# A change to a kernel

A Trainium2 kernel in raw Bass. Each change is traced through the code before it is run; then its result is given, and at the end why.

## The inputs

From the reference program:

~~~python
D_MODEL = 1024
BATCH = 1
SEQ = 256
DEPTH = 1
HG_HEADS = 4
HG_DK = 128
HG_DV = 128
HG_KEY_WIDTH = HG_HEADS * HG_DK
HG_WIDTH = HG_HEADS * HG_DV
HG_CHUNK = 64
MB_HEADS = 8
MB_DH = 64
MB_WIDTH = MB_HEADS * MB_DH
MB_BLOCK = 256
MB_TOPK = 3
MB_QCHUNK = 16
REL_BUCKETS = 32
REL_MAX_DIST = 128
N_GROUPS = 4
EXPERTS_PER_GROUP = 8
N_EXPERTS = N_GROUPS * EXPERTS_PER_GROUP
TOP_K = 2
EXPERT_HIDDEN = 512
MOE_BLOCK = 128
DN_ALPHA = (2.0 * DEPTH) ** 0.25
DN_BETA = (8.0 * DEPTH) ** -0.25
NORM_EPS = 1e-5
IN_SIZES = (HG_KEY_WIDTH, HG_KEY_WIDTH, HG_WIDTH, HG_WIDTH, MB_WIDTH, MB_WIDTH, MB_WIDTH, D_MODEL, D_MODEL)
IN_COLS = sum(IN_SIZES)
DEPTH_2 = 2
FOX_HEADS = 8
FOX_HEAD_DIM = 64
DIFF_HEADS = 4
DIFF_HEAD_DIM = 64
DIFF_V_DIM = 2 * DIFF_HEAD_DIM
FOX_WIDTH = FOX_HEADS * FOX_HEAD_DIM
DIFF_WIDTH = DIFF_HEADS * DIFF_V_DIM
MIX_WIDTH = FOX_WIDTH + DIFF_WIDTH
D_FF = 2816
Q_BLOCK = 128
ROPE_THETA = 10000.0
FFN_RES_WEIGHT = 0.5
IN_COLS_2 = int(sum(IN_SPLITS))
def setup_inputs(seed=0):
    out = dict(first_inputs(seed))
    for name, value in second_inputs(seed + 1).items():
        if name != "x":
            out[name + "_2"] = value
    return out
def setup_inputs(seed=0):
    import zlib
    import numpy as np
    out = dict(_drawn_inputs(seed))
    spreads = {}
    factors = {'lb_logits': 3.875,
     'hg_norm_g': 2.798,
     'rel_bias': 3.114,
     'b_group': 4.058,
     'b_expert': 4.35,
     'ffn1_norm_2': 4.287,
     'lambda_q1_2': 4.528,
     'diff_subln_2': 17.005,
     'ffn2_norm_2': 5.815,
     'final_norm_2': 7.493,
     'mix_norm_2': 2.973,
     'lambda_q2_2': 3.714,
     'lambda_k2_2': 3.305}
    for name, (base, spread) in spreads.items():
        noise = np.random.default_rng([zlib.crc32(name.encode()), seed]).standard_normal(out[name].shape)
        drawn = base * np.exp(spread * noise) if base else spread * noise
        out[name] = __import__('jax').numpy.asarray(drawn.astype(out[name].dtype))
    for name, factor in factors.items():
        out[name] = (out[name] * factor).astype(out[name].dtype)
    return out
~~~

## The kernel

This version passes the check below. Parts that the changes do not touch are left out, as marked.

~~~python
import math
from contextlib import ExitStack
import numpy as np
import concourse.bass as bass
from concourse import mybir
F32 = mybir.dt.float32
F32R = mybir.dt.float32r
I32 = mybir.dt.int32
ALU = mybir.AluOpType
ACT = mybir.ActivationFunctionType
AX = mybir.AxisListType
P = 128
T = 256
TT = T // P
D = 1024
KB = D // P
# ... lines 17 to 20 left out
DH = 64
# ... lines 22 to 25 left out
EXPERTS = GROUPS * PER_GROUP
ROUTED = GROUPS + EXPERTS
TOP_K = 2
LAYERS = 2
D_FF = 2816
CHUNKS = D_FF // P
# ... lines 32 to 35 left out
SLOT = PER_SLOT * P
RING = 8
PLACES = (6, 7, 0, 1, 5)
HI_BUFS = 3
PART_A = 16
FIRST_RAW = 4
VCOLS = 256
V_SLOTS = 4
# ... lines 44 to 49 stand in the diff
PAIRED = 8
MIX_ORDER = ("d0", "d1", "v2", "d2", "d3", "f0", "f1", "v3", "f2", "f3", "v0", "v1")
# ... lines 52 to 64 left out
WINDOWS = T // WIN
GROUP = P // WIN
ASSIGNED = T * TOP_K
ROUTER_AT = 8 * P
FIRST_UNITS = 22
LAYER_UNITS = len(MIX_ORDER)
LOCAL = T
# ... lines 72 to 78 stand in the diff
LAYER_PARAMS = {"ffn1": 8, "mix": 8, "ffn2": 8, "subln": 1, "lam": 4}
ROWS = {"b_router": ROUTED}
def offsets(widths):
    at, out = 0, {}
# ... lines 83 to 105 left out
MOE_RING = (0, 1, 6, 7, 2, 3, 4, 5)
EXPERT_SETS = 3
ROUNDS = EXPERTS // EXPERT_SETS
LAST_EXPERTS = EXPERTS % EXPERT_SETS
FIRST_FULL = [len(range(i, FIRST_SLOTS, FIRST_RAW)) if i < FIRST_RAW else 1 for i in range(len(PLACES))]
THIRDS = 3
FIRST_UNREAD = 8
THIRD = SLOT // THIRDS
# ... lines 114 to 122 left out
    def mark(self, instruction):
        instruction.then_inc(self.sem, 1)
        self.n += 1
# ... lines 126 to 132 left out
def program(nc, x_in, first_w, moe_w, layer_w, consts_in, late_in, iota_in, params_in, rows_in, b_v_in, out):
    ctx = ExitStack()
    with ctx:
        def sb(name, shape, dt=F32):
            return ctx.enter_context(nc.sbuf_tensor(name, shape, dt))
        def overlaid(name, shape, before, parts, after):
            with nc.sbuf_tensor(name, shape, F32) as first:
# ... lines 140 to 147 left out
        def S(name):
            if name not in sems:
                sems[name] = ctx.enter_context(nc.semaphore(name))
            return sems[name]
        c_at, c_n = offsets(CONSTS)
        late_at, late_n = offsets(LATE)
        p_at, p_n = offsets(PARAMS)
# ... lines 155 to 157 left out
        params = sb("params", [P, p_n])
# ... lines 159 to 169 left out
        meta = sb("meta", [1, 2 * EXPERTS], I32)
# ... lines 171 to 212 left out
        AREA_SLOTS = EXPERT_SLOTS * SLOT
        iota, picked = area[:, AREA_SLOTS:AREA_SLOTS + WINDOWS * P], area[:, AREA_SLOTS + WINDOWS * P:AREA_SLOTS + 10 * P]\
            .rearrange("p (s n) -> p s n", s=2)
        after_sums = sq[:, :, :].rearrange("p k t -> p (k t)")
        share, picked_t, y = (after_sums[:, i * T:(i + 1) * T].rearrange("p (s n) -> p s n", s=2) for i in range(3))
        share_t = after_sums[:, 3 * T:4 * T]
        two = {n: after_sums[:, 4 * T + i * P:4 * T + (i + 1) * P] for i, n in enumerate(("sg", "hid", "hid_t"))}
        pick = after_sums[:, 6 * T:6 * T + TT * WIN].rearrange("p (j n) -> p j n", j=TT)
        router_g = probs_t[:, :, :, :].rearrange("p u j t -> p (u j t)")[:, 0:KB * ROUTED]\
            .rearrange("p (k n) -> p k n", k=KB)
        router_parts = probs_t[:, :, :, :].rearrange("p u j t -> p (u j t)")[:, KB * ROUTED:2 * KB * ROUTED]\
            .rearrange("p (k n) -> p k n", k=KB)
# ... lines 225 to 230 stand in the diff
        partner = h_t
        forget_masks = (h_t[:, 0:6, :].rearrange("p n t -> p (n t)").rearrange("p (h k) -> p h k", k=3 * P),
# ... lines 233 to 239 left out
        bank = ctx.enter_context(nc.psum_tensor("bank", [P, 8, 512], F32))
        ps = [bank[:, i, :] for i in range(8)]
# ... lines 242 to 244 left out
        def wide_hi(k):
            return lo_last[:, 0, (8 + k) * T:(9 + k) * T] if k < 4 else hid_own[:, k // 2 - 2, k % 2, :]
        def wide_lo(k):
            return lo_last[:, 0, k * T:(k + 1) * T]
# ... lines 249 to 252 left out
        def first_raw(n):
            return ring[:, PLACES[n % FIRST_RAW], :]
        def first_lo(n):
            place = PLACES[n % FIRST_RAW]
            return lo_first[:, place, :] if place < 2 else lo_last[:, place - 5, :]
        def first_hi(n):
            return w_hi[:, n % HI_BUFS, :]
        def first_split(n, third=THIRDS - 1):
            return THIRDS * n + third + 1 if n < 2 else n + 1 + 2 * (THIRDS - 1)
# ... lines 262 to 277 left out
        def const(name, parts=P):
            at, n = c_at[name]
            return consts[0:parts, at:at + n]
# ... lines 281 to 368 left out
        def settled(eng):
            eng.sem_inc(S("waits_passed"), 1)
        layer_full = [S(f"layer_full{i}") for i in range(len(PLACES))]
        pair_full = [S(f"pair_full{i}") for i in range(EXPERT_SETS * EXPERT_PAIRS)]
        third_landed = layer_full[0], layer_full[4], S("last_third_landed")
# ... lines 374 to 382 left out
        ones, ident = const("ones"), const("ident")
# ... lines 384 to 547 left out
                m = pool.tensor_scalar(x_t[:, k, :], x_t[:, k, :], param("ln1_b", k), None, ALU.add)
# ... lines 549 to 561 left out
        def _(pe):
# ... lines 563 to 570 left out
            def second_norm_sums():
# ... lines 572 to 596 left out
                pe.matmul(ps[6][:, 0:1], ones, bias_sum, start=True, stop=True).then_inc(S("sum_ready"), 1)
            def keep_clock(n, bank=3):
                for _ in range(n):
                    pe.matmul(half(bank, 0), ident, consts[:, 0:T], start=True, stop=True)
            def product(out_ap, a_hi, a_lo, b_hi, b_lo, start, stop, **flags):
                pe.matmul(out_ap, a_hi, b_hi, start=start, stop=False, **flags)
                pe.matmul(out_ap, a_hi, b_lo, start=False, stop=False, **flags)
                return pe.matmul(out_ap, a_lo, b_hi, start=False, stop=stop, **flags)
            def score(n):
# ... lines 606 to 609 left out
                for j in range(TT):
                    for unit in range(2):
                        rows_of = slice(DH * unit, DH * (unit + 1))
                        last = pe.matmul(ps[2 + unit][:, SEEN[j]], mq[rows_of, n, j * P:(j + 1) * P],
                                         mk[rows_of, n, 0:(j + 1) * P], start=True, stop=True)
                last.then_inc(S("score_done"), 1)
            def turn(n):
# ... lines 617 to 619 left out
                for unit in range(2):
                    for i in range(3):
                        last = pe.transpose(ps[6 + unit][:, i * P:(i + 1) * P],
                                            seen[:, 2 * (n % 2) + unit, i * P:(i + 1) * P], ident)
                last.then_inc(S("turned"), 1)
            def values(n):
# ... lines 626 to 631 left out
                for i in range(TT):
                    for unit in range(2):
                        at = 512 + (2 * n + unit) * DH
                        last = pe.matmul(ps[5][DH * unit:DH * (unit + 1), i * P:T], vtok[:, i, at:at + DH],
# ... lines 636 to 642 stand in the diff
                    last = pe.matmul(ps[4][WIN * h:WIN * (h + 1), 0:T], const("one_row")[:, WIN - 1 - d:2 * WIN - 1 - d],
                                     band_p[:, d % 2, h, :], start=d == 0, stop=d == SUB - 1)
                last.then_inc(S("band_done"), 1)
            def turn_band():
                pe.wait_ge(S("band_rows_ready"), 1)
                for j in range(TT):
                    last = pe.transpose(ps[4][:, j * P:(j + 1) * P], band_rows[:, j * P:(j + 1) * P], ident)
                last.then_inc(S("band_turned"), 1)
            def level(m):
# ... lines 652 to 657 left out
                for h in range(HG_HEADS):
                    if m == 3:
                        last = pe.matmul(ps[7][:, h * P:(h + 1) * P], k_hg[:, h, 0:P], q_hg[:, h, P:T],
                                         start=True, stop=True)
                    for j in range(TT if m < 3 else 0):
                        late_t = q_hg[:, h, j * P:(j + 1) * P].rearrange("p (c two l) -> p c two l", two=2, l=n)[:, :, 1, :]
                        at = (2 * h + j) * (P // 2)
                        last = pe.matmul(ps[(2, 3, 6)[m]][:, at:at + P // 2].rearrange("p (c l) -> p c l", l=n),
                                         k_hg[:, h, j * P:(j + 1) * P], late_t, start=True, stop=True)
                last.then_inc(S("level_done"), 1)
            def hg_out():
# ... lines 669 to 671 left out
                for h in range(HG_HEADS):
# ... lines 673 to 675 left out
                    last = pe.matmul(ps[bank][:, h % 2 * T + P:(h % 2 + 1) * T], vtok[:, 1, h * P:(h + 1) * P],
                                     hg_scores[:, h, 2, :], start=False, stop=True, skip_group_check=True)
                last.then_inc(S("hg_o_ready"), 1)
# ... lines 679 to 691 left out
            def quarter(u, n):
# ... lines 693 to 728 left out
                elif u == 21:
                    hg_factors()
            def column_block(u, side, i, out_ap):
                n, at = slot_of_block(i), i % 3 * KB
                if i == 0:
                    pe.wait_ge(S("band_p_zero"), 1)
# ... lines 735 to 756 stand in the diff
                        m.then_inc(S("proj_done"), 1)
                    if k % 4 == 3:
                        quarter(u, 2 * side + k // 4)
            def value_block(u, i):
                n = V_FIRST + i
                pe.wait_ge(S("lo_a_ready"), first_split(n))
                for j in range(TT):
                    tokens = slice(j * P, (j + 1) * P)
# ... lines 765 to 823 left out
            for j in range(2, KB):
# ... lines 825 to 830 left out
                if j % 2:
                    last.then_inc(S("wide_done"), 1)
                elif j == 6:
                    last.then_inc(S("slot_used"), 1)
# ... lines 835 to 842 left out
            pe.matmul(half(0, 0), ones, x_t[:, KB - 1, :], start=False, stop=True).then_inc(S("sum_ready"), 1)
# ... lines 844 to 868 left out
            for j in range(TT):
                for k in range(KB):
# ... lines 871 to 893 stand in the diff
                    for g in range(GROUP):
                        rows_of = slice(WIN * g, WIN * (g + 1))
                        m = pe.matmul(half(4 + g, side), y[rows_of, side, :], share_t[rows_of, :],
# ... lines 897 to 902 stand in the diff
                    if at % SLOT < D:
                        pe.wait_ge(S("last_slot_full"), 16)
                elif at % (2 * SLOT) < D:
# ... lines 906 to 968 stand in the diff
                expert(ROUNDS, held, held == LAST_EXPERTS - 1)
            pe.wait_ge(S("moe_done"), 1)
            combine(False, "wide_done")
            second_norm_sums()
            def norm_sum(value):
                pe.wait_ge(S("sq_summed"), value - 1)
                pe.matmul(half(norm_bank(value), 0), ones, sq[:, 0, :], start=True, stop=True).then_inc(S("sum_ready"), 1)
# ... lines 976 to 978 left out
            def block_ready(value, k):
                pe.wait_ge(S("h_ready"), FIRST_H + KB * (value - 1) + k + 1)
            def last_sums(p):
                pe.wait_ge(S("sq_ready"), PAIRS * (1 + 3 * LAYERS) + p + 1)
                for k in (2 * p, 2 * p + 1):
                    if k == KB - 1:
                        pe.wait_ge(S("sq_ready"), PAIRS * (2 + 3 * LAYERS) + 1)
# ... lines 986 to 1216 left out
        def _(act):
            own = Chain(act, S("act_own"))
            def root(name, value, out_ap, in_ap, told):
                act.wait_ge(S(name), value)
                act.activation(out_ap, in_ap, ACT.Sqrt).then_inc(S(told), 1)
# ... lines 1222 to 1235 left out
            def copy_turned(n):
                act.wait_ge(S("turned"), n + 1)
                if n:
                    act.wait_ge(S("o_ready"), n)
# ... lines 1240 to 1262 stand in the diff
            def copy_band():
                act.wait_ge(S("band_done"), SUB)
                act.copy(band_rows, ps[4][:, 0:T]).then_inc(S("band_rows_ready"), 1)
# ... lines 1266 to 1393 left out
            second = routing[:, 960:960 + TT]
            act.activation(second, second, ACT.Exp).then_inc(S("second_exp"), 1)
            act.wait_ge(S("factor_spread"), 2)
            act.copy(stat[:, 1, :], ps[1][:, T:2 * T]).then_inc(S("router_in"), 1)
            act.wait_ge(S("x_tok_done"), 1)
            for j in range(TT):
                for i in range(2):
# ... lines 1401 to 1427 stand in the diff
                    return
                act.wait_ge(layer_full[q % len(PLACES)], 16 * (FIRST_FULL[q % len(PLACES)] + q // len(PLACES) + 1))
# ... lines 1430 to 1432 left out
                act.copy(hi_of(q)[:, cols], ring[:, PLACES[q % len(PLACES)], cols]).then_inc(S("hi_a_ready"), 1)
            def hi_b(q):
                if has_b(q) and q < LAYERS * LAYER_SLOTS:
                    cols = b_part(q)
                    act.copy(hi_of(q)[:, cols], ring[:, PLACES[q % len(PLACES)], cols]).then_inc(S("hi_b_ready"), 1)
# ... lines 1438 to 1640 left out
        def _(dve):
            own = Chain(dve, S("dve_own"))
            tt, ts, stt = dve.tensor_tensor, dve.tensor_scalar, dve.scalar_tensor_tensor
            def over(a, n, where=1):
                v = a.unsqueeze(where)
                return v.to_broadcast([*v.shape[:where], n, *v.shape[where + 1:]])
            def scores_in(n):
# ... lines 1648 to 1651 left out
                first = 2 * (n % 2)
# ... lines 1653 to 1660 left out
                ts(small[:, first:first + 2, 1, :], small[:, first:first + 2, 0, :], -1.0, None, ALU.mult)\
                    .then_inc(S("negmax_ready"), 1)
            def reciprocals(n):
                dve.wait_ge(S("exp_ready"), n + 1)
                first = 2 * (n % 2)
                dve.reciprocal(small[:, first:first + 2, 3, :], small[:, first:first + 2, 2, :])\
                    .then_inc(S("recip_ready"), 1)
# ... lines 1668 to 1680 stand in the diff
                tt(first_lo(n)[:, cols], first_raw(n)[:, cols], first_hi(n)[:, cols].bitcast(F32), ALU.subtract)\
                    .then_inc(S("lo_a_ready"), 1)
            def update(value, p, x_by, by, banks=(4, 5, 6, 7)):
                dve.wait_ge(S("wide_done"), wide_before(value) + p + 1)
                xb, pb = x_t[:, 2 * p:2 * p + 2, :], halves(banks[p])
                if by == 1.0:
                    m = stt(xb, xb, x_by, pb, ALU.mult, ALU.add)
# ... lines 1688 to 1711 left out
            def last_update(at, k):
# ... lines 1713 to 1715 left out
                stt(x_t[:, k, :], ps[to][:, T:2 * T], 0.5, x_t[:, k, :], ALU.mult, ALU.add).then_inc(S("x_updates"), 1)
            def rms_factor(value):
                dve.wait_ge(S("sum_ready"), 4 + value)
                ts(stat[:, 1, :], half_of(norm_bank(value)), 1.0 / D, EPS, ALU.mult, ALU.add).then_inc(S("var_ready"), 1)
# ... lines 1720 to 1762 left out
            def second_norm():
# ... lines 1764 to 1766 left out
                for p in range(PAIRS):
                    pair = x_t[:, 2 * p:2 * p + 2, :]
                    stt(pair, over(ps[0][:, 0:T], 2), -1.0 / D, pair, ALU.mult, ALU.add).then_inc(S("centred"), 1)
# ... lines 1770 to 1775 left out
                ts(r_tok[:], ps[1][:, 0:TT], 1.0 / D, EPS, ALU.mult, ALU.add).then_inc(S("var_ready"), 1)
# ... lines 1777 to 1789 left out
            def first_factor():
# ... lines 1791 to 1793 left out
                own(stt(stat[:, 1, :], half_of(5), 2.0, stat[:, 1, :], ALU.mult, ALU.add))
# ... lines 1795 to 1798 left out
            def residual_scaled(p):
                pair = x_t[:, 2 * p:2 * p + 2, :]
# ... lines 1801 to 1809 stand in the diff
            tt(lbs[:, 4:8], l0, lbs[:, 0:4], ALU.subtract)
            tt(lbs[:, 8:12], l1, lbs[:, 0:4], ALU.subtract).then_inc(S("lb_shifted"), 1)
            ts(negb, param("b_in", 4, 4), -1.0, None, ALU.mult)
            at = p_at["layers"][0] + l_at["ffn1"][0]
            tt(negb_tile[:, 4:12], param("ln2_b", 0, KB), params[:, at:at + KB], ALU.mult)
# ... lines 1815 to 1823 left out
            ts(lbs[:, 20:24], param("b_in", 12, 4), DH ** -0.5, None, ALU.mult).then_inc(S("lb_ready"), 1)
# ... lines 1825 to 2040 left out
            top1, top2, den, w1, w2 = (routing[:, a:a + TT] for a in (616, 618, 620, 622, 624))
            second = routing[:, 960:960 + TT]
            assigned = table(0, EXPERTS)
# ... lines 2044 to 2056 left out
            tt(shifted, lg, over(gmax, GROUPS, 2), ALU.subtract).then_inc(S("group_shifted"), 1)
# ... lines 2058 to 2066 left out
            tt(second, top2, top1, ALU.subtract).then_inc(S("second_shifted"), 1)
            first_of(masked, top2, const("rev_expert"), keyed, e2)
            tt(assigned, e1, e2, ALU.add).then_inc(S("assigned_ready"), 1)
            dve.wait_ge(S("group_exp"), 1)
            own(dve.tensor_reduce(gsum, shifted, AX.X, ALU.add))
            own(dve.reciprocal(pgrp, gsum))
            dve.wait_ge(S("second_exp"), 1)
            own(ts(den, second, 1.0, None, ALU.add))
# ... lines 2075 to 2130 stand in the diff
            def layer_constants(layer):
                for i in range(2):
# ... lines 2133 to 2135 left out
                tt(lams[:, 5:6], gain(layer, "subln", 0), lam_init(layer, 1), ALU.mult)
            def swiglu(layer, f):
# ... lines 2138 to 2146 left out
                for c in range(CHUNKS):
# ... lines 2148 to 2150 left out
                    both, sg, hid = gate_pair[:, n % 2], gate_pair[:, n % 2, 0, :], gate_pair[:, n % 2, 1, :]
                    tt(both, bank[:, first_bank:first_bank + 2, 0:T], both, ALU.add).then_inc(S("halves_summed"), 1)
                    dve.wait_ge(S("halves_summed"), n + 1)
                    tt(sg, sg, stat[:, 3, :], ALU.mult).then_inc(S("gate_scaled"), 1)
# ... lines 2155 to 2165 left out
                    tt(hid_lo, hid, hid_hi.bitcast(F32), ALU.subtract).then_inc(S("hid_made"), 1)
# ... lines 2167 to 2357 left out
            for p in range(PAIRS):
                pair = h_t[:, 2 * p:2 * p + 2, :]
                tt(pair, pair, over(ps[0][:, T:2 * T], 2), ALU.mult).then_inc(S("h_made"), 1)
def constant_tables():
    idx = np.arange(P)
# ... lines 2363 to 2371 left out
    band = (np.arange(SUB)[None, None, :] == (idx % SUB)[:, None, None] + np.arange(SUB)[None, :, None])
    init = [0.8 - 0.6 * math.exp(-0.3 * n) for n in range(LAYERS)]
    tables = {
        "ident": np.eye(P), "ones": np.ones((P, P)), "tri": idx[:, None] <= idx[None, :],
        "tri_strict": idx[:, None] < idx[None, :], "band": band.reshape(P, -1),
        "blk": (idx // SUB)[:, None] == np.arange(P // SUB)[None, :],
        "one_row": np.tile(np.arange(2 * WIN - 1) == WIN - 1, (P, 1)),
# ... lines 2379 to 2385 stand in the diff
    angle = np.concatenate([t.astype(np.float32)[:, None] * inv[None, :]] * 2, axis=1)
    causal = np.concatenate([np.where(t[None, :(j + 1) * P] <= (idx + j * P)[:, None], 0.0, NEG)
# ... lines 2388 to 2390 left out
    iota = np.tile((1 + WIN * np.arange(WINDOWS)[:, None, None] + np.arange(WIN)[None, None, :]
                    + np.zeros((1, GROUP, 1))).reshape(1, WINDOWS * P), (P, 1))
    pack = lambda names, of: np.concatenate([np.asarray(of[n], np.float32) for n in names], axis=1)
# ... lines 2394 to 2399 left out
def slots(a, n):
    full = np.zeros((P, n * SLOT), np.float32)
# ... lines 2402 to 2412 left out
def layouts(i):
    w, b = i["w_in"][0], i["b_in"][0]
    at = {}
    first = 0
    for name, n in (("q", 512), ("f", 512), ("v", 512), ("g", 512), ("mq", 512), ("mk", 512), ("mv", 512),
                    ("ga", 1024), ("gb", 1024)):
        at[name] = slice(first, first + n)
        first += n
    early, later = ("q", "f", "g"), ("mq", "mk", "ga", "gb")
# ... lines 2422 to 2432 left out
        both = flat(up, down).reshape(P, EXPERT_PAIRS, 2 * SLOT)
# ... lines 2434 to 2437 left out
        for first, name in ((0, "ffn1"), (FFN2_AT, "ffn2")):
# ... lines 2439 to 2444 left out
        w2 = i["w_in_2"][n]
# ... lines 2446 to 2457 left out
        for j, ks in enumerate(((4, 5), (6, 7), (0, 1), (2, 3))):
# ... lines 2459 to 2469 left out
    params = np.concatenate([
        b_in, columns(i["lb_logits"][0]), columns(i["lb_logits"][1]), columns(i["hg_norm_g"][0]),
        columns(i["ln1_g"][0]), columns(i["ln1_b"][0]), columns(i["ln2_g"][0]), columns(i["ln2_b"][0]),
        rel, columns(i["final_norm_2"]), *per_layer], axis=1)
# ... lines 2474 to 2476 left out
    consts, late, iota = constant_tables()
# ... lines 2478 to 2492 left out
~~~

## The check

Each version is built for the chip and then run in the instruction-level simulator with its race detector on. The run must end, and the outputs must be finite and agree with the reference within bounds. A version can fail by a data race, a semaphore race, a deadlock, NaN or inf, wrong values, a read of memory that it has not written, or a refusal by the build. The simulator fills memory that was never written with NaN and refuses most reads of bytes that still belong to an earlier tile. The race detector takes semaphore waits and drains, with what follows from them, as order. Queue order serves between TensorE's matmuls and transposes, except in the row-tile case below; on another engine it does not order a compute instruction's write after an earlier compute instruction's read, whatever the distance. It also counts as data races, when nothing orders them, two engines on one PSUM bank and 32-partition quadrant, reads included; two matmuls from different row tiles of one tiling mode into one bank and quadrant; and two Pool instructions in which different Q7 cores both read or both write the same 16 partitions, the cores being counted from each operand's start partition. A wait on an engine's compute instruction covers its earlier compute instructions. Most reads of SBUF or PSUM bytes last written under another tensor's name are refused, padding included.

## Change 1, to the kernel above

~~~diff
--- before.py
+++ after.py
@@ -44,6 +44,7 @@
 T_BLOCKS = 36
 FIRST_SLOTS = 16 + 6
 EXPERT_SLOTS = 4
+FIRST_PASS = "first"
 MOE_SLOTS = EXPERTS * EXPERT_SLOTS
 EXPERT_PAIRS = EXPERT_SLOTS // 2
 WIN = 32
@@ -72,7 +73,7 @@
 SEEN = (slice(0, P), slice(P, 3 * P))
 CONSTS = {"ident": P, "ones": P, "tri": P, "tri_strict": P, "band": SUB * SUB,
           "blk": P // SUB, "one_row": 2 * WIN - 1, "rev_group": GROUPS, "rev_expert": EXPERTS, "bucket": T,
-          "lam_init": 2 * LAYERS, "full": WINDOWS - 1}
+          "lam_init": 2 * LAYERS, "full": WINDOWS, "pack": EXPERTS}
 LATE = {"cos": T, "sin": T, "causal": 3 * P, "fbias": LAYERS * 8}
 PARAMS = {"b_in": T_BLOCKS, "lb": 8, "hg_g": 4, "ln1_g": 8, "ln1_b": 8, "ln2_g": 8, "ln2_b": 8,
           "rel": 8, "final": 8, "layers": LAYERS * 29}
@@ -225,6 +226,7 @@
         router_b = probs_t[:, :, :, :].rearrange("p u j t -> p (u j t)")[:, 2 * KB * ROUTED:(2 * KB + 1) * ROUTED]
         routing = probs[:, 0:2, :, :].rearrange("p r a t -> p (r a t)")
         counts_t = probs[0:EXPERTS, 2, :, :].rearrange("p a t -> p (a t)")
+        passes_of, more_of = counts_t[:, 0:1], counts_t[:, 8:8 + WINDOWS]
         three = carve({"qk": (16, T), "od": (4, T), "ncum": (T,), "ffn": (4, T),
                        "late": (late_n,)}, AREA - SPLIT)
         qk, od, ncum = three["qk"], three["od"], three["ncum"]
@@ -636,7 +638,6 @@
                                          seen_t[:, unit, i * T:(i + 1) * T - i * P], start=i == 0, stop=i == TT - 1,
                                          skip_group_check=True)
                 last.then_inc(S("o_ready"), 1)
-            pe.wait_ge(S("x_loaded"), 16)
             def diagonal(d):
                 pe.wait_ge(S("band_p_ready"), d + 1)
                 for h in range(HG_HEADS):
@@ -735,22 +736,27 @@
                     for _ in range(FIRST_UNREAD):
                         pe.matmul(half(7, 0), h_t[:, 0, 0:P], h_t[:, 1, :], start=True, stop=True)
                     pe.wait_ge(S("hi_a_ready"), 1)
-                    for k in range(KB):
-                        pe.wait_ge(S("h_ready"), k + 1)
-                        cols = slice(k * P, (k + 1) * P)
-                        pe.matmul(out_ap, first_hi(0)[:, cols], wide_hi(k), start=k == 0, stop=False)
-                        pe.matmul(out_ap, first_hi(0)[:, cols], wide_lo(k), start=False, stop=False)
+                    for early in range(2):
+                        ks = range(4 * early, 4 * early + 4)
+                        for k in ks:
+                            pe.wait_ge(S("h_ready"), k + 1)
+                            cols = slice(k * P, (k + 1) * P)
+                            pe.matmul(out_ap, first_hi(0)[:, cols], wide_hi(k), start=k == 0, stop=False)
+                            pe.matmul(out_ap, first_hi(0)[:, cols], wide_lo(k), start=False, stop=False)
+                        if not early:
+                            pe.wait_ge(S("lo_a_ready"), 1)
+                        for k in ks:
+                            cols = slice(k * P, (k + 1) * P)
+                            pe.matmul(out_ap, first_lo(0)[:, cols], wide_hi(k), start=False, stop=k == KB - 1)
+                    return
                 if n < 2:
                     pe.wait_ge(S("lo_a_ready"), first_split(n, i % 3))
                 elif i % 3 == 0:
                     pe.wait_ge(S("lo_a_ready"), first_split(n))
                 for k in range(KB):
                     cols = slice((at + k) * P, (at + k + 1) * P)
-                    if i == 0:
-                        m = pe.matmul(out_ap, first_lo(0)[:, cols], wide_hi(k), start=False, stop=k == KB - 1)
-                    else:
-                        m = product(out_ap, first_hi(n)[:, cols], first_lo(n)[:, cols], wide_hi(k), wide_lo(k),
-                                    k == 0, k == KB - 1)
+                    m = product(out_ap, first_hi(n)[:, cols], first_lo(n)[:, cols], wide_hi(k), wide_lo(k),
+                                k == 0, k == KB - 1)
                     if k == KB - 1 and i % 3 == 2:
                         m.then_inc(S("slot_used"), 1)
                     elif k == KB - 1 and side == 1:
@@ -871,23 +877,6 @@
                     last = pe.transpose(ps[4 + 2 * j + k // 4][:, k % 4 * P:(k % 4 + 1) * P],
                                         h_t[:, k, j * P:(j + 1) * P], ident)
             last.then_inc(S("x_tok_done"), 1)
-            keep_clock(3, 0)
-            pe.wait_ge(S("assigned_ready"), 1)
-            assigned = routing[:, 0:TT * EXPERTS].rearrange("p (j e) -> p j e", j=TT)
-            strict = const("tri_strict")
-            pe.matmul(ps[3][:, 0:EXPERTS], strict, assigned[:, 0, :], start=True, stop=True)
-            pe.matmul(ps[3][:, EXPERTS:2 * EXPERTS], ones, assigned[:, 0, :], start=True, stop=False)
-            pe.matmul(ps[3][:, EXPERTS:2 * EXPERTS], strict, assigned[:, 1, :], start=False, stop=True)
-            pe.matmul(ps[3][0:EXPERTS, P:2 * P], assigned[:, 0, :], ones, start=True, stop=False)
-            pe.matmul(ps[3][0:EXPERTS, P:2 * P], assigned[:, 1, :], ones, start=False, stop=True)\
-                .then_inc(S("counts_done"), 1)
-            keep_clock(1, 0)
-            pe.wait_ge(S("counts_ready"), 1)
-            few = strict[0:EXPERTS, 0:EXPERTS]
-            pe.matmul(ps[2][:, 160:160 + EXPERTS], counts_t[:, P:2 * P], ident[0:EXPERTS, 0:EXPERTS],
-                      start=True, stop=True)
-            pe.matmul(ps[2][:, 192:192 + EXPERTS], counts_t[:, P:2 * P], few, start=True, stop=True)\
-                .then_inc(S("starts_done"), 1)
             x_tok = vtok
             def combine(start, told=None):
                 for side in range(2):
@@ -897,6 +886,23 @@
                                       start=start and side == 0, stop=True, skip_group_check=True)
                         if told and side:
                             m.then_inc(S(told), 1)
+            keep_clock(2, 0)
+            pe.wait_ge(S("assigned_ready"), 1)
+            assigned = routing[:, 0:TT * EXPERTS].rearrange("p (j e) -> p j e", j=TT)
+            strict = const("tri_strict")
+            pe.matmul(ps[3][:, 0:EXPERTS], strict, assigned[:, 0, :], start=True, stop=True)
+            pe.matmul(ps[3][:, EXPERTS:2 * EXPERTS], ones, assigned[:, 0, :], start=True, stop=False)
+            pe.matmul(ps[3][:, EXPERTS:2 * EXPERTS], strict, assigned[:, 1, :], start=False, stop=True)
+            pe.matmul(ps[3][0:EXPERTS, P:P + 1], assigned[:, 0, :], ones[:, 0:1], start=True, stop=False)
+            pe.matmul(ps[3][0:EXPERTS, P:P + 1], assigned[:, 1, :], ones[:, 0:1], start=False, stop=True)\
+                .then_inc(S("counts_done"), 1)
+            pe.wait_ge(S("x_tok_ready"), 1)
+            pe.wait_ge(S("combine_zero"), 1)
+            combine(True)
+            pe.wait_ge(S("counts_ready"), 1)
+            pe.matmul(ps[0][0:1, 320:320 + EXPERTS], passes_of[:, 0:1], const("pack", EXPERTS), start=True, stop=True)
+            pe.matmul(ps[0][0:1, 352:352 + EXPERTS], passes_of[:, 0:1], strict[0:EXPERTS, 0:EXPERTS],
+                      start=True, stop=True).then_inc(S("starts_done"), 1)
             def expert_weights(held, at, turn, last):
                 m = EXPERT_SLOTS * held + at // SLOT
                 if last and at // SLOT == EXPERT_SLOTS - 1:
@@ -906,63 +912,69 @@
                     pe.wait_ge(pair_full[m // 2], 32 + 16 * turn)
                     settled(pe)
                 return moe_slot(m)[:, at % SLOT:at % SLOT + D]
-            pe.wait_ge(S("x_tok_ready"), 1)
-            pe.wait_ge(S("combine_zero"), 1)
-            combine(True)
-            keep_clock(3, 0)
-            pe.wait_ge(S("meta_ready"), 1)
+            def expert_pass(nth, turn, held, last):
+                pe.wait_ge(S("share_t_ready"), nth)
+                pe.wait_ge(S("select_ready"), nth)
+                settled(pe)
+                for j in range(TT):
+                    for g in range(GROUP):
+                        m = pe.matmul(ps[2][WIN * g:WIN * (g + 1), 0:T], pick[:, j, :],
+                                      x_tok[:, j, T * g:T * (g + 1)], start=j == 0, stop=j == TT - 1)
+                m.then_inc(S("picked_done"), 1)
+                pe.wait_ge(S("picked_ready"), nth)
+                settled(pe)
+                for side in range(2):
+                    m = pe.transpose(ps[1][:, P * (1 + side):P * (2 + side)], picked[:, side, :], ident)
+                m.then_inc(S("picked_turned"), 1)
+                pe.wait_ge(S("picked_t_ready"), nth)
+                settled(pe)
+                rounds = 0 if turn is FIRST_PASS else turn
+                for k in range(KB):
+                    weights = expert_weights(held, k * D, rounds, last)
+                    tokens = picked_t[:, k % 2, k // 2 * WIN:(k // 2 + 1) * WIN]
+                    for g in range(GROUP):
+                        m = pe.matmul(ps[0][WIN * g:WIN * (g + 1), 0:T], tokens, weights[:, T * g:T * (g + 1)],
+                                      start=k == 0, stop=k == KB - 1)
+                    if k == 2:
+                        m.then_inc(S("expert_slot0_used"), 1)
+                    elif k == 5:
+                        m.then_inc(S("expert_slot1_used"), 1)
+                m.then_inc(S("up_done"), 1)
+                if turn is FIRST_PASS:
+                    pe.wait_ge(S("meta_ready"), 1)
+                    pe.reg_mov(passes_end, pe.value_load(meta[0:1, 0:1], min_val=1, max_val=WINDOWS))
+                pe.wait_ge(S("y_ready"), nth)
+                settled(pe)
+                combine(False)
+                for j in range(TT):
+                    m = pe.transpose(ps[2][:, T + j * P:T + (j + 1) * P], share[:, j, :], ident)
+                m.then_inc(S("share_turned"), 1)
+                pe.wait_ge(S("hid_ready"), nth)
+                settled(pe)
+                pe.transpose(ps[1][:, 0:P], two["hid"], ident).then_inc(S("hid_turned"), 1)
+                pe.wait_ge(S("hid_t_ready"), nth)
+                settled(pe)
+                for k in range(4):
+                    weights = expert_weights(held, (KB + k) * D, rounds, last)
+                    tokens = two["hid_t"][:, k * WIN:(k + 1) * WIN]
+                    for g in range(GROUP):
+                        m = pe.matmul(ps[3][WIN * g:WIN * (g + 1), 0:T], tokens, weights[:, T * g:T * (g + 1)],
+                                      start=k == 0, stop=k == 3)
+                    if k == 0:
+                        m.then_inc(S("expert_slot2_used"), 1)
+                m.then_inc(S("down_done"), 1)
             def expert(turn, held, last=False):
                 packed = pe.value_load(meta[0:1, bass.ds(EXPERT_SETS * turn + held, 1)], min_val=1,
                                        max_val=16 * (EXPERTS + ASSIGNED // WIN) + WINDOWS)
                 before, passes = packed // 16, packed % 16
                 with pe.Fori(0, passes) as w:
-                    pe.wait_ge(S("share_t_ready"), before + w + 1)
-                    pe.wait_ge(S("select_ready"), before + w + 1)
-                    settled(pe)
-                    for j in range(TT):
-                        for g in range(GROUP):
-                            m = pe.matmul(ps[2][WIN * g:WIN * (g + 1), 0:T], pick[:, j, :],
-                                          x_tok[:, j, T * g:T * (g + 1)], start=j == 0, stop=j == TT - 1)
-                    m.then_inc(S("picked_done"), 1)
-                    pe.wait_ge(S("picked_ready"), before + w + 1)
-                    settled(pe)
-                    for side in range(2):
-                        m = pe.transpose(ps[1][:, P * (1 + side):P * (2 + side)], picked[:, side, :], ident)
-                    m.then_inc(S("picked_turned"), 1)
-                    pe.wait_ge(S("picked_t_ready"), before + w + 1)
-                    settled(pe)
-                    for k in range(KB):
-                        weights = expert_weights(held, k * D, turn, last)
-                        tokens = picked_t[:, k % 2, k // 2 * WIN:(k // 2 + 1) * WIN]
-                        for g in range(GROUP):
-                            m = pe.matmul(ps[0][WIN * g:WIN * (g + 1), 0:T], tokens, weights[:, T * g:T * (g + 1)],
-                                          start=k == 0, stop=k == KB - 1)
-                        if k == 2:
-                            m.then_inc(S("expert_slot0_used"), 1)
-                        elif k == 5:
-                            m.then_inc(S("expert_slot1_used"), 1)
-                    m.then_inc(S("up_done"), 1)
-                    pe.wait_ge(S("y_ready"), before + w + 1)
-                    settled(pe)
-                    combine(False)
-                    for j in range(TT):
-                        m = pe.transpose(ps[2][:, T + j * P:T + (j + 1) * P], share[:, j, :], ident)
-                    m.then_inc(S("share_turned"), 1)
-                    pe.wait_ge(S("hid_ready"), before + w + 1)
-                    settled(pe)
-                    pe.transpose(ps[1][:, 0:P], two["hid"], ident).then_inc(S("hid_turned"), 1)
-                    pe.wait_ge(S("hid_t_ready"), before + w + 1)
-                    settled(pe)
-                    for k in range(4):
-                        weights = expert_weights(held, (KB + k) * D, turn, last)
-                        tokens = two["hid_t"][:, k * WIN:(k + 1) * WIN]
-                        for g in range(GROUP):
-                            m = pe.matmul(ps[3][WIN * g:WIN * (g + 1), 0:T], tokens, weights[:, T * g:T * (g + 1)],
-                                          start=k == 0, stop=k == 3)
-                        if k == 0:
-                            m.then_inc(S("expert_slot2_used"), 1)
-                    m.then_inc(S("down_done"), 1)
-            with pe.Fori(0, ROUNDS) as turn:
+                    expert_pass(before + w + 1, turn, held, last)
+            passes_end = pe.alloc_register("first_passes")
+            with pe.Fori(0, passes_end) as w:
+                expert_pass(w + 1, FIRST_PASS, 0, False)
+            for held in range(1, EXPERT_SETS):
+                expert(0, held)
+            with pe.Fori(1, ROUNDS) as turn:
                 for held in range(EXPERT_SETS):
                     expert(turn, held)
             for held in range(LAST_EXPERTS):
@@ -1240,23 +1252,28 @@
                 for unit in range(2):
                     m = act.copy(seen_t[:, unit, :], ps[6 + unit][:, 0:3 * P])
                 m.then_inc(S("turned_copied"), 1)
+            def hi_third(n, i):
+                if n == 0:
+                    act.wait_ge(third_landed[i], 16)
+                cols = slice(THIRD * i, THIRD * (i + 1))
+                act.copy(first_hi(n)[:, cols], first_raw(n)[:, cols]).then_inc(S("hi_a_ready"), 1)
             def split_hi(n):
                 act.wait_ge(layer_full[n % FIRST_RAW], 16 * (n // FIRST_RAW + 1))
                 if n >= HI_BUFS:
                     first_slot_used(act, n - HI_BUFS)
                 if n < 2:
                     for i in range(THIRDS):
-                        if n == 0:
-                            act.wait_ge(third_landed[i], 16)
-                        cols = slice(THIRD * i, THIRD * (i + 1))
-                        act.copy(first_hi(n)[:, cols], first_raw(n)[:, cols]).then_inc(S("hi_a_ready"), 1)
+                        hi_third(n, i)
                     return
                 cols = slice(0, first_width(n))
                 act.copy(first_hi(n)[:, cols], first_raw(n)[:, cols]).then_inc(S("hi_a_ready"), 1)
             act.wait_ge(S("x_loaded"), 16)
             for k in range(KB):
+                if k == 4:
+                    hi_third(0, 0)
                 act.copy(wide_hi(k), x_t[:, k, :]).then_inc(S("h_hi_ready"), 1)
-            split_hi(0)
+            hi_third(0, 1)
+            hi_third(0, 2)
             act.wait_ge(S("lb_shifted"), 1)
             act.activation(lbs[:, 4:12], lbs[:, 4:12], ACT.Exp).then_inc(S("lb_exp"), 1)
             act.wait_ge(S("params_loaded"), 16)
@@ -1401,27 +1418,38 @@
                     m = act.activation(vtok[:, j, i * 512:(i + 1) * 512], ps[4 + 2 * j + i][:, :], ACT.Copy,
                                        scale=r_tok[:, j:j + 1])
             m.then_inc(S("x_tok_ready"), 1)
-            act.wait_ge(S("meta_ready"), 1)
+            act.wait_ge(S("starts_done"), 1)
+            act.copy(meta[0:1, :], ps[0][0:1, 320:320 + 2 * EXPERTS]).then_inc(S("meta_ready"), 1)
             act.activation(lbs[:, 1:2], lbs[:, 4:5], ACT.Silu)
             act.sem_inc(S("y_ready"), 1)
             act.sem_inc(S("share_t_ready"), 1)
-            with act.Fori(0, EXPERTS) as e:
+            def expert_pass(nth, passes_end=None):
+                act.wait_ge(S("picked_done"), nth)
+                settled(act)
+                act.copy(picked, ps[2][:, 0:T].rearrange("p (s n) -> p s n", s=2)).then_inc(S("picked_ready"), 1)
+                act.wait_ge(S("up_done"), nth)
+                settled(act)
+                act.activation(two["sg"], ps[0][:, 0:P], ACT.Silu).then_inc(S("moe_silu"), 1)
+                if passes_end:
+                    act.wait_ge(S("meta_ready"), 1)
+                    act.reg_mov(passes_end, act.value_load(meta[0:1, 0:1], min_val=1, max_val=WINDOWS))
+                act.wait_ge(S("share_turned"), nth)
+                settled(act)
+                act.copy(share_t, ps[2][:, T:2 * T]).then_inc(S("share_t_ready"), 1)
+                act.wait_ge(S("down_done"), nth)
+                settled(act)
+                act.copy(y, ps[3][:, 0:T].rearrange("p (s n) -> p s n", s=2)).then_inc(S("y_ready"), 1)
+            def expert(e):
                 packed = act.value_load(meta[0:1, bass.ds(e, 1)], min_val=1,
                                         max_val=16 * (EXPERTS + ASSIGNED // WIN) + WINDOWS)
                 before, passes = packed // 16, packed % 16
                 with act.Fori(0, passes) as w:
-                    act.wait_ge(S("picked_done"), before + w + 1)
-                    settled(act)
-                    act.copy(picked, ps[2][:, 0:T].rearrange("p (s n) -> p s n", s=2)).then_inc(S("picked_ready"), 1)
-                    act.wait_ge(S("up_done"), before + w + 1)
-                    settled(act)
-                    act.activation(two["sg"], ps[0][:, 0:P], ACT.Silu).then_inc(S("moe_silu"), 1)
-                    act.wait_ge(S("share_turned"), before + w + 1)
-                    settled(act)
-                    act.copy(share_t, ps[2][:, T:2 * T]).then_inc(S("share_t_ready"), 1)
-                    act.wait_ge(S("down_done"), before + w + 1)
-                    settled(act)
-                    act.copy(y, ps[3][:, 0:T].rearrange("p (s n) -> p s n", s=2)).then_inc(S("y_ready"), 1)
+                    expert_pass(before + w + 1)
+            passes_end = act.alloc_register("first_passes")
+            with act.Fori(0, passes_end) as w:
+                expert_pass(w + 1, passes_end)
+            with act.Fori(1, EXPERTS) as e:
+                expert(e)
             act.copy(lbs[:, 0:1], lbs[:, 4:5]).then_inc(S("moe_done"), 1)
             def hi_a(q):
                 if q >= LAYERS * LAYER_SLOTS:
@@ -1668,13 +1696,15 @@
             def output(n):
                 dve.wait_ge(S("o_ready"), n + 1)
                 dve.tensor_copy(attended[:, n, :], ps[5][:, 0:T]).then_inc(S("o_copied"), 1)
+            def lo_third(n, i):
+                dve.wait_ge(S("hi_a_ready"), first_split(n, i))
+                cols = slice(THIRD * i, THIRD * (i + 1))
+                tt(first_lo(n)[:, cols], first_raw(n)[:, cols], first_hi(n)[:, cols].bitcast(F32), ALU.subtract)\
+                    .then_inc(S("lo_a_ready"), 1)
             def split_lo(n):
                 if n < 2:
                     for i in range(THIRDS):
-                        dve.wait_ge(S("hi_a_ready"), first_split(n, i))
-                        cols = slice(THIRD * i, THIRD * (i + 1))
-                        tt(first_lo(n)[:, cols], first_raw(n)[:, cols], first_hi(n)[:, cols].bitcast(F32), ALU.subtract)\
-                            .then_inc(S("lo_a_ready"), 1)
+                        lo_third(n, i)
                     return
                 dve.wait_ge(S("hi_a_ready"), first_split(n))
                 cols = slice(0, first_width(n))
@@ -1801,9 +1831,12 @@
                 tt(pair, pair, over(stat[:, 2, :], 2), ALU.mult).then_inc(S("scaled"), 1)
             dve.wait_ge(S("x_loaded"), 16)
             for k in range(KB):
+                if k == 4:
+                    lo_third(0, 0)
                 dve.wait_ge(S("h_hi_ready"), k + 1)
                 tt(wide_lo(k), x_t[:, k, :], wide_hi(k).bitcast(F32), ALU.subtract).then_inc(S("h_ready"), 1)
-            split_lo(0)
+            lo_third(0, 1)
+            lo_third(0, 2)
             dve.wait_ge(S("params_loaded"), 16)
             l0, l1 = param("lb", 0, 4), param("lb", 4, 4)
             own(tt(lbs[:, 0:4], l0, l1, ALU.max))
@@ -2075,56 +2108,61 @@
             own(dve.reciprocal(den, den))
             own(tt(w1, pgrp, den, ALU.mult))
             own(tt(w2, w1, second, ALU.mult))
+            def selected(e, first):
+                for j in range(TT):
+                    m = ts(pick[:, j, :], iota[:, bass.ds(first, WIN)], rank_of[:, j, bass.ds(e, 1)], None, ALU.is_equal)
+                m.then_inc(S("select_ready"), 1)
+            def shared(e, first):
+                for j in range(TT):
+                    ts(share[:, j, :], iota[:, bass.ds(first, P)], rank_of[:, j, bass.ds(e, 1)],
+                       shares[:, j, bass.ds(e, 1)], ALU.is_equal, ALU.mult)
+            def picked_moved(nth):
+                dve.wait_ge(S("picked_turned"), nth)
+                settled(dve)
+                by_block = params[:, p_at["ln1_b"][0]:p_at["ln1_b"][0] + KB].rearrange("p (g s) -> p s g", s=2)
+                tt(picked_t.rearrange("p s (g n) -> p s g n", n=WIN),
+                   ps[1][:, P:3 * P].rearrange("p (s g n) -> p s g n", s=2, n=WIN), over(by_block, WIN, 3), ALU.add)\
+                    .then_inc(S("picked_t_ready"), 1)
+            def hidden(nth):
+                dve.wait_ge(S("moe_silu"), nth)
+                settled(dve)
+                tt(two["hid"], two["sg"], ps[0][:, P:2 * P], ALU.mult).then_inc(S("hid_ready"), 1)
+                dve.wait_ge(S("hid_turned"), nth)
+                settled(dve)
+                dve.tensor_copy(two["hid_t"], ps[1][:, 0:P]).then_inc(S("hid_t_ready"), 1)
+            own.mark(tt(shares, e1, over(w1, EXPERTS, 2), ALU.mult))
+            own(tt(keyed, e2, over(w2, EXPERTS, 2), ALU.mult))
+            own.mark(tt(shares, shares, keyed, ALU.add))
             dve.wait_ge(S("counts_done"), 1)
-            cnt, passes = counts_t[:, 0:P], counts_t[:, P:2 * P]
-            more = counts_t[:, 2 * P:2 * P + WINDOWS - 1]
-            own(dve.tensor_copy(cnt, ps[3][0:EXPERTS, P:2 * P]))
-            own(ts(more, const("full", EXPERTS), cnt[:, 0:1], None, ALU.is_lt))
-            own(dve.tensor_reduce(cnt[:, 1:2], more, AX.X, ALU.add))
-            ts(passes, const("ones", EXPERTS), cnt[:, 1:2], None, ALU.add).then_inc(S("counts_ready"), 1)
-            own(stt(rank_of, ps[3][:, 0:TT * EXPERTS].rearrange("p (j n) -> p j n", j=TT), 1.0, assigned,
-                    ALU.add, ALU.mult))
-            own(tt(shares, e1, over(w1, EXPERTS, 2), ALU.mult))
-            own(tt(keyed, e2, over(w2, EXPERTS, 2), ALU.mult))
-            own(tt(shares, shares, keyed, ALU.add))
-            dve.wait_ge(S("starts_done"), 1)
-            own(dve.tensor_copy(routing[0:1, 704:704 + 2 * EXPERTS], ps[2][0:1, 160:160 + 2 * EXPERTS]))
-            passes_f, before_f = (routing[0:1, 704 + i * EXPERTS:704 + (i + 1) * EXPERTS] for i in range(2))
-            packed_f = routing[0:1, 768:768 + EXPERTS]
-            own.mark(stt(packed_f, before_f, 16.0, passes_f, ALU.mult, ALU.add))
+            own(ts(more_of, const("full", EXPERTS), ps[3][0:EXPERTS, P:P + 1], None, ALU.is_lt))
+            dve.tensor_reduce(passes_of, more_of, AX.X, ALU.add).then_inc(S("counts_ready"), 1)
+            own.mark(stt(rank_of, ps[3][:, 0:TT * EXPERTS].rearrange("p (j n) -> p j n", j=TT), 1.0, assigned,
+                         ALU.add, ALU.mult))
             own.wait()
-            dve.tensor_copy(meta[0:1, EXPERTS:2 * EXPERTS], before_f)
-            dve.tensor_copy(meta[0:1, 0:EXPERTS], packed_f).then_inc(S("meta_ready"), 1)
             dve.wait_ge(S("iota_loaded"), 16)
-            dve.wait_ge(S("meta_ready"), 1)
-            with dve.Fori(0, EXPERTS) as e:
+            passes_end = dve.alloc_register("first_passes")
+            with dve.Fori(0, passes_end) as w:
+                first = nc.s_assert_within(w * P, 0, (WINDOWS - 1) * P,
+                                           skip_runtime_bounds_check_because="an expert has at most T tokens")
+                selected(0, first)
+                shared(0, first)
+                picked_moved(w + 1)
+                dve.wait_ge(S("meta_ready"), 1)
+                dve.reg_mov(passes_end, dve.value_load(meta[0:1, 0:1], min_val=1, max_val=WINDOWS))
+                hidden(w + 1)
+            def expert(e):
                 packed = dve.value_load(meta[0:1, bass.ds(e, 1)], min_val=1,
                                         max_val=16 * (EXPERTS + ASSIGNED // WIN) + WINDOWS)
                 before, passes_r = packed // 16, packed % 16
                 with dve.Fori(0, passes_r) as w:
                     first = nc.s_assert_within(w * P, 0, (WINDOWS - 1) * P,
                                                skip_runtime_bounds_check_because="an expert has at most T tokens")
-                    for j in range(TT):
-                        place = rank_of[:, j, bass.ds(e, 1)]
-                        m = ts(pick[:, j, :], iota[:, bass.ds(first, WIN)], place, None,
-                               ALU.is_equal)
-                    m.then_inc(S("select_ready"), 1)
-                    for j in range(TT):
-                        place = rank_of[:, j, bass.ds(e, 1)]
-                        ts(share[:, j, :], iota[:, bass.ds(first, P)], place,
-                           shares[:, j, bass.ds(e, 1)], ALU.is_equal, ALU.mult)
-                    dve.wait_ge(S("picked_turned"), before + w + 1)
-                    settled(dve)
-                    by_block = params[:, p_at["ln1_b"][0]:p_at["ln1_b"][0] + KB].rearrange("p (g s) -> p s g", s=2)
-                    tt(picked_t.rearrange("p s (g n) -> p s g n", n=WIN),
-                       ps[1][:, P:3 * P].rearrange("p (s g n) -> p s g n", s=2, n=WIN), over(by_block, WIN, 3), ALU.add)\
-                        .then_inc(S("picked_t_ready"), 1)
-                    dve.wait_ge(S("moe_silu"), before + w + 1)
-                    settled(dve)
-                    tt(two["hid"], two["sg"], ps[0][:, P:2 * P], ALU.mult).then_inc(S("hid_ready"), 1)
-                    dve.wait_ge(S("hid_turned"), before + w + 1)
-                    settled(dve)
-                    dve.tensor_copy(two["hid_t"], ps[1][:, 0:P]).then_inc(S("hid_t_ready"), 1)
+                    selected(e, first)
+                    shared(e, first)
+                    picked_moved(before + w + 1)
+                    hidden(before + w + 1)
+            with dve.Fori(1, EXPERTS) as e:
+                expert(e)
             dve.wait_ge(S("x_by_pool"), 2)
             residual(2, ALPHA, 1.0)
             second_norm()
@@ -2379,7 +2417,8 @@
         "rev_group": np.tile(np.arange(GROUPS, 0, -1), (P, 1)),
         "rev_expert": np.tile(np.arange(EXPERTS, 0, -1), (P, 1)),
         "bucket": np.concatenate([by_distance, np.zeros((P - BUCKETS, T))]),
-        "full": np.tile(WIN * np.arange(1, WINDOWS) + 0.5, (P, 1)),
+        "full": np.tile(np.append(-1.0, WIN * np.arange(1, WINDOWS) + 0.5), (P, 1)),
+        "pack": np.pad(16.0 * (idx[:EXPERTS, None] < idx[None, :EXPERTS]) + np.eye(EXPERTS), ((0, P - EXPERTS), (0, 0))),
         "lam_init": np.tile(np.array([[v, 1.0 - v] for v in init]).reshape(1, -1), (P, 1)),
     }
     inv = (1.0 / (np.float32(10000.0) ** (np.arange(0, DH, 2, dtype=np.float32) / np.float32(DH)))).astype(np.float32)
~~~

### Trace

1. Hunks in order.
- Constants: `FIRST_PASS`; `full` widens to WINDOWS = 8 columns (first entry -1.0); new table `pack`, 32 columns.
- `passes_of` = `counts_t[:, 0:1]`, `more_of` = `counts_t[:, 8:16]`.
- PE: `pe.wait_ge(S("x_loaded"), 16)` removed.
- PE `column_block` i == 0: two halves of four k, wait on `lo_a_ready` 1, early `return`.
- PE routing: moved below `combine`; counts go to `ps[3][0:32, 128:129]`; `combine(True)` moves ahead of the `counts_ready` wait; pack and prefix matmuls go to `ps[0][0:1, 320:384]`.
- PE, ACT, DVE: expert 0 peeled into `Fori(0, passes_end)`, with the register set inside the body from `meta[0, 0]`.
- ACT: `hi_third(0, 0)` at k == 4; ACT now writes `meta` from `ps[0]`.
- DVE: `lo_third(0, 0)` at k == 4; `shares` formed before `counts_done` with `own.mark`; counts read from PSUM as a pointer scalar.

2. Start-up, deadlock question. ACT: copies k = 0..3 (`h_hi_ready` 4), `hi_third(0, 0)` (`hi_a_ready` 1), k = 4..7, thirds 1 and 2 (`hi_a_ready` 2, 3). DVE: k = 0..3 (`h_ready` 4), `lo_third(0, 0)` waits `first_split(0, 0)` = 1 and gives `lo_a_ready` 1, then k = 4..7. PE: `hi_a_ready` 1, `h_ready` 1..4, `lo_a_ready` 1, `h_ready` 5..8. Every wait points back along that chain, so no cycle forms. The dropped `layer_full[0]` wait of `split_hi(0)` is `third_landed[0]`, the same semaphore and value 16.

3. Columns: twelve D-wide blocks over four slots give SLOT = 3072, THIRD = 1024 = KB·P, so block 0 reads only third 0, which `lo_a_ready` 1 covers. `start` is set on k == 0 only, `stop` on the last lo matmul. The `return` skips increments: i = 0 has `i % 3` = 0; `proj_done` needs side 1; `quarter(u, 0)` and `quarter(u, 1)` at k = 3, 7 are skipped for block 0. The body of `quarter` and the callers are left out.

4. Removed `x_loaded` wait: the first PE matmuls follow `band_p_zero` and read `h_t`; later reads follow `h_ready`, which DVE raises after its own `x_loaded` wait. `x_t` is thereby ordered. What else that DMA semaphore counts is left out.

5. Values. `more_of[e, c] = full[c] < count[e]` with full = -1, 32.5, …, 224.5: count 0 gives 1 pass, 33 gives 2, 256 gives 8, equal to the old 1 + sum. `pack[k, n]` = 16·(k < n) + (k == n), so column n is 16·before + passes; n = 0 gives passes alone, in 1..8, fitting `value_load(..., min_val=1, max_val=WINDOWS)`. The maximum 16·48 + 8 is exact in fp32. One PSUM pointer scalar with one SBUF tensor input, both from partition 0, is legal for VectorE. The second `start=True` on `ps[0]` clears bits, not data, as the Trainium skill's page PSUM — Partial Sum Buffer states.

6. Bank 3. PE's last write raises `counts_done`; DVE reads after it. PE next writes bank 3 in the down matmuls, after `hid_t_ready` 1, raised by a later DVE instruction. Ordered.

7. Bank 0. `keep_clock(2, 0)` stands where `keep_clock(3, 0)` stood. Columns 320:384 are written after `counts_ready`; ACT reads after `starts_done`. PE's up matmuls of pass 1 write bank 0 after `picked_ready` 1, raised by the ACT copy that follows the `meta` copy in program order, and a wait on an engine's compute instruction covers its earlier compute instructions. DVE reads `ps[0][:, P:2P]` after `moe_silu` 1. The conflict closes at `picked_ready`.

8. `combine(True)` keeps its waits `x_tok_ready` and `combine_zero`; banks 4..7 were last read by ACT's `vtok` copies, which raise `x_tok_ready`. It reads `y` and `share_t`; ACT rewrites `share_t` after `share_turned` 1, a later PE instruction. ACT's `sem_inc` of `y_ready` and `share_t_ready` follow `starts_done`, which needs `combine(True)` and `counts_ready`; none of those waits on ACT's loop.

9. Pass counts. Expert 0, passes p0: nth = 1..p0 on all three engines; expert 1 has before = p0, nth from p0 + 1. PE runs experts 1, 2, then turns 1..9 (3..29), then the last two (30, 31): 32 in all. `pair_full` waits use `rounds` = 0, value 32, as turn 0 did. `meta_ready` is raised once; each `value_load` follows a wait on it, and `meta` is written once.

10. Does the first trip run? `passes_end = pe.alloc_register("first_passes")` is followed directly by `Fori(0, passes_end)` with no write before entry. A loop that tests at entry would read an unset register; one that tests at the back edge finds it set by `reg_mov`. The Trainium skill does not say which, nor whether `Fori` snapshots the bound. The printed lines show no failure; it stays an open risk on all three engines.

11. DVE chain. `Chain` prints only `mark` (increment, no wait); `own(...)` is used for dependent ops and `own.wait()` after `mark`. `own.mark(shares = e1·w1)`, then `own(keyed = e2·w2)` waits the full count, covering both before the add. `keyed` was last used in `first_of`, before several `own` waits. `own.mark(add)` is covered by `own(ts(more_of...))`. `tensor_reduce` reads `more_of` after that wait. `own.mark(stt(rank_of...))` then `own.wait()` precede `selected`. PE reads `passes_of` after `counts_ready`. The read-after-write hazard of the page VectorE: DVE Perf Modes is closed at each of these by a wait.

12. Bank 2. The old `starts_done` writes leave it. Pass 1's pick matmuls follow `select_ready` 1 and `share_t_ready` 1, raised later than DVE's and ACT's earlier routing reads. The rewrite of `pick` in pass 2 follows DVE's waits `picked_turned` 1 and `hid_turned` 1, past PE's reads of `pick` and `share`.

13. ACT copies PSUM fp32 into I32 `meta`; the values are exact integers, and both halves of `meta` are written. `if passes_end:` tests a register object or None; its truth value is builder behaviour. `lbs[:, 0:1]` and `lbs[:, 1:2]` are separate bytes. Space grows by 33 floats per partition in `consts`; no total can be formed.

14. Weighing. No printed line gives a certain fault. The possible ones rank: the unset `passes_end` at loop entry (step 10), then the skipped `quarter` calls and the removed `x_loaded` wait, both decided by left-out lines. The riskiest new access is ACT's read of `ps[0][0:1, 320:384]` against PE's up matmuls on bank 0, closed by `pe.wait_ge(S("picked_ready"), nth)`. The forecast is a pass.

Verdict before the run: it passes the check (chance of passing: 62 in 100).

### Result

The version passed the check. It also gave the right result on a Trainium2 chip.

## Why change 1 passed

A near version failed with a data race:

~~~text
PsumBankConflict: PSUM bank conflict (core 0): PE WRITE(bank) and the earlier Activation READ(bank) both use PSUM bank 2, partitions 0-31, and nothing orders them: the earlier instruction is Activation instruction #143 and engine PE is only synchronized with Activation instructions through #142.
Prior Instruction I-10573 : ACT TensorCopy wait:S[starts_done]>=1 out=[dt.int32@meta_set:[[64, 1], [1, 64]]] in=[dt.float32@bank_set+1344:[[4096, 1], [1, 64]]]  update:S[meta_ready]++1
[cut]
~~~

From that version to this one:

~~~diff
--- before.py
+++ after.py
@@ -897,8 +897,10 @@
             pe.matmul(ps[3][0:EXPERTS, P:P + 1], assigned[:, 1, :], ones[:, 0:1], start=False, stop=True)\
                 .then_inc(S("counts_done"), 1)
-            keep_clock(1, 0)
+            pe.wait_ge(S("x_tok_ready"), 1)
+            pe.wait_ge(S("combine_zero"), 1)
+            combine(True)
             pe.wait_ge(S("counts_ready"), 1)
-            pe.matmul(ps[2][0:1, 320:320 + EXPERTS], passes_of[:, 0:1], const("pack", EXPERTS), start=True, stop=True)
-            pe.matmul(ps[2][0:1, 352:352 + EXPERTS], passes_of[:, 0:1], strict[0:EXPERTS, 0:EXPERTS],
+            pe.matmul(ps[0][0:1, 320:320 + EXPERTS], passes_of[:, 0:1], const("pack", EXPERTS), start=True, stop=True)
+            pe.matmul(ps[0][0:1, 352:352 + EXPERTS], passes_of[:, 0:1], strict[0:EXPERTS, 0:EXPERTS],
                       start=True, stop=True).then_inc(S("starts_done"), 1)
             def expert_weights(held, at, turn, last):
@@ -911,5 +913,4 @@
                     settled(pe)
                 return moe_slot(m)[:, at % SLOT:at % SLOT + D]
-            keep_clock(1, 0)
             def expert_pass(nth, turn, held, last):
                 pe.wait_ge(S("share_t_ready"), nth)
@@ -945,7 +946,5 @@
                 pe.wait_ge(S("y_ready"), nth)
                 settled(pe)
-                if turn is FIRST_PASS:
-                    pe.wait_ge(S("combine_zero"), 1)
-                combine(turn is FIRST_PASS)
+                combine(False)
                 for j in range(TT):
                     m = pe.transpose(ps[2][:, T + j * P:T + (j + 1) * P], share[:, j, :], ident)
@@ -971,5 +970,4 @@
                 with pe.Fori(0, passes) as w:
                     expert_pass(before + w + 1, turn, held, last)
-            pe.wait_ge(S("x_tok_ready"), 1)
             passes_end = pe.alloc_register("first_passes")
             with pe.Fori(0, passes_end) as w:
@@ -1422,5 +1420,5 @@
             m.then_inc(S("x_tok_ready"), 1)
             act.wait_ge(S("starts_done"), 1)
-            act.copy(meta[0:1, :], ps[2][0:1, 320:320 + 2 * EXPERTS]).then_inc(S("meta_ready"), 1)
+            act.copy(meta[0:1, :], ps[0][0:1, 320:320 + 2 * EXPERTS]).then_inc(S("meta_ready"), 1)
             act.activation(lbs[:, 1:2], lbs[:, 4:5], ACT.Silu)
             act.sem_inc(S("y_ready"), 1)
~~~

The riskiest new access is ScalarE's `act.copy(meta[0:1, :], ps[0][0:1, 320:320 + 2 * EXPERTS])`. PE waits on `meta_ready` only after the first up matmuls, so another wait must order the read before PE's next write to its bank.

The rule is the message's: a PE write and an ACT read of one PSUM bank, partitions 0-31, with no order, conflict. The Trainium skill's page PSUM — Partial Sum Buffer agrees: another address in the same bank and quadrant still collides.

In the near version the copy read bank 2: offset 1344 = 2·512 + 320. The PE instruction is cut from the message. It is likely the first pick matmul into `ps[2][WIN * g:WIN * (g + 1), 0:T]`, whose g = 0 writes partitions 0-31. Its waits are `x_tok_ready`, raised by ACT's last `vtok` copy, `select_ready`, raised by DVE, and `share_t_ready`, whose first count is `act.sem_inc`, a sequencer increment and no completion signal. PE was thus ordered only through #142, short of the copy, #143.

Here the pick matmuls keep those waits, but the copy reads bank 0. PE next writes bank 0 in the up matmuls, after `pe.wait_ge(S("picked_ready"), nth)`. The ACT copy of `picked` raises that count, and it follows the `meta` copy on ACT; by the check's rule the wait covers the earlier instruction.

The trace in hindsight. The forecast was right. Step 7 decided it, closing the bank 0 read at `picked_ready`, the access on which the near version failed in bank 2. Step 12 leaned partly on `share_t_ready` 1 as order for bank 2; that count is a `sem_inc`, and the near version's message shows PE was not ordered past ACT's copy by it; here no new ACT read stands in bank 2. Steps 3, 4 and 12 rested on left-out lines, steps 10 and 13 on builder behaviour, step 11 on an inferred `own`. The simulator pass and the right result on the chip settle the unset `passes_end`, the skipped `quarter` calls and the removed `x_loaded` wait for these inputs.

To carry over. When a small PSUM read is added on ACT or DVE, find PE's next write to that bank and quadrant, at any columns, and check that waits or drains, with what follows from them, order it after the read: for instance, that PE has waited on an increment attached to that read or to a later compute instruction of the same engine. A bare `sem_inc` after the read, with no wait for the read and no drain between, is not such an increment.
